# A change to a kernel

A Trainium2 kernel in raw Bass. Each change is traced through the code before it is run; then its result is given, and at the end why.

## The inputs

From the reference program:

~~~python
D_MODEL = 1024
BATCH = 1
SEQ = 512
DEPTH = 1
GRID_W = 64
CTX_LEN = 256
RET_HEADS = 4
RET_DK = 128
RET_DV = 128
RET_CHUNK = 128
GLA_HEADS = 4
GLA_DK = 64
GLA_DV = 128
GLA_RANK = 16
GLA_TAU = 16.0
GLA_CHUNK = 64
RET_WIDTH = RET_HEADS * RET_DV
GLA_WIDTH = GLA_HEADS * GLA_DV
D_MIX = RET_WIDTH + GLA_WIDTH
D_FF = 2816
N_MOD = 9
ROPE_BASE = 10000.0
EPS = 1e-6
IN_WIDTHS = (RET_HEADS * RET_DK, RET_HEADS * RET_DK, RET_WIDTH, RET_WIDTH,
             GLA_HEADS * GLA_DK, GLA_HEADS * GLA_DK, GLA_WIDTH, GLA_WIDTH, GLA_RANK, GLA_RANK)
IN_COLS = sum(IN_WIDTHS)
IN_SPLITS = tuple(int(v) for v in np.cumsum(IN_WIDTHS)[:-1])
N_ATTN_HEADS = 8
HEAD_DIM = 64
ATTN_WIDTH = N_ATTN_HEADS * HEAD_DIM
N_RG_BLOCKS = 8
RG_WIDTH = 512
RG_BLOCK = RG_WIDTH // N_RG_BLOCKS
MIX_WIDTH = ATTN_WIDTH + RG_WIDTH
IN_COLS_2 = 3 * ATTN_WIDTH + 2 * RG_WIDTH
DILATED_PATTERNS = ((128, 1), (512, 4), (2048, 16))
BAND_BLOCK = 64
ROPE_THETA = 10000.0
CONV_WIDTH = 4
RG_C = 8.0
def setup_inputs(seed=0):
    out = dict(first_inputs(seed))
    for name, value in second_inputs(seed + 1).items():
        if name != "x":
            out[name + "_2"] = value
    return out
def setup_inputs(seed=0):
    import zlib
    import numpy as np
    out = dict(_drawn_inputs(seed))
    spreads = {}
    factors = {'norm1_w': 5.843,
     'ret_norm_w': 6.61,
     'gla_norm_w': 6.976,
     'norm3_w': 6.271,
     'rg_a_b_2': 8.0,
     'rg_x_b_2': 8.0,
     'norm_cross_g_2': 8.0,
     'norm_mem_g_2': 6.988,
     'norm_mlp_g_2': 5.491}
    for name, (base, spread) in spreads.items():
        noise = np.random.default_rng([zlib.crc32(name.encode()), seed]).standard_normal(out[name].shape)
        drawn = base * np.exp(spread * noise) if base else spread * noise
        out[name] = jnp.asarray(drawn.astype(out[name].dtype))
    for name, factor in factors.items():
        out[name] = (out[name] * factor).astype(out[name].dtype)
    return out
~~~

## The kernel

This version passes the check below. Parts that the changes do not touch are left out, as marked.

~~~python
import math
from contextlib import ExitStack
import numpy as np
import concourse.bass as bass
from concourse import mybir
P = 128
D = 1024
KC = D // P
LAT, CTX = 512, 256
TOK = LAT + CTX
HALF = TOK // 2
DFF = 2816
FF = DFF // P
FF_GROUPS = (8, 8, 6)
assert sum(FF_GROUPS) == FF
DFF2 = 4096
NMOD = 9
EPS = 1e-6
RING = 4
PANEL = KC * P
ADA_RING = 3
ADA_PE = 16
ADA_COLS = ADA_PE * P
# ... lines 24 to 42 stand in the diff
P_FFN1 = 0
P_WIN = P_FFN1 + N_FFN1
L1_OUTS = len(L1_SIZES) * KC
P_WOUT = P_WIN + 28
# ... lines 47 to 54 left out
VEC_WIDTHS = dict(norm1_w=8, norm2_w=8, norm3_w=8, final_norm_w=8, norm_mix_g_2=8, norm_cross_g_2=8, norm_mem_g_2=8,
                  norm_mlp_g_2=8, norm_final_g_2=8, ada_b=72, ret_norm_w=4, gla_norm_w=4, gla_gate_b_f=2,
                  gla_gate_b_b=2, conv_b_2=4, conv_w_2=16, rg_a_b_2=8, rg_x_b_2=8, rg_lambda_2=8)
VEC_AT, _n = {}, 0
for _k, _w in VEC_WIDTHS.items():
    VEC_AT[_k] = _n
    _n += _w
N_VEC = _n
# ... lines 63 to 92 left out
def build(nc, x_t, ctx_t, cond, ada_t, vecs, panels, lr_w, gate_w, decays, rope_grid, u_tab, level_masks, diag2, ident_h,
# ... lines 94 to 97 left out
    with ExitStack() as stack:
# ... lines 99 to 102 left out
        R_RAW, R_HI, R_LO, R_XL, R_XC, R_H, R_G = 0, 16 * KB, 32 * KB, 48 * KB, 64 * KB, 72 * KB, 120 * KB
        R_TMP, R_ADA, R_VEC = 168 * KB, 180 * KB, 202 * KB
# ... lines 105 to 114 left out
        g1_hi = at("g1_hi", 4 * TOK, R_G, f32r)
# ... lines 116 to 126 left out
        prod = at("prod", 2 * TOK, R_TMP + 6 * KB)
# ... lines 128 to 135 left out
        mods = at("mods", 2 * NMOD * KC, R_VEC + 800)
        scales = at("scales", 5 * KC, R_VEC + 1408)
        gates = at("gates", 4 * KC, R_VEC + 1664)
# ... lines 139 to 237 left out
        ada_used = sem("ada_used")
# ... lines 239 to 245 left out
        silu_done, up_evac, ghi_done, g_ready, down_evac = (sem(n) for n in ("silu_done", "up_evac", "ghi_done", "g_ready", "down_evac"))
# ... lines 247 to 304 left out
        def vcol(name, j=0, n=1):
            return vec[:, VEC_AT[name] + j:VEC_AT[name] + j + n]
        def mod(row, part):
            c = (row * NMOD + part) * KC
            return mods[:, c:c + KC]
        class Norm:
            def __init__(self, n, T, A, B, last=False):
                self.n, self.T, self.A, self.B, self.last = n, T, A, B, last
                self.xn0 = {4: 3, 7: 4}.get(n, n) * KC
# ... lines 314 to 322 left out
        def md(row, part):
            return lambda kc: mods[:, (row * NMOD + part) * KC + kc:(row * NMOD + part) * KC + kc + 1]
        def vc(name):
            return lambda kc: vcol(name, kc)
        norms = [Norm(0, TOK, (sc(0), sc(1)), (md(0, 0), md(1, 0))),
                 Norm(1, TOK, (sc(2), sc(3)), (md(0, 3), md(1, 3))),
                 Norm(2, LAT, (sc(4),), (md(0, 6),)),
                 Norm(3, LAT, (vc("final_norm_w"),), None, True),
                 Norm(4, LAT, (sc(0),), None),
                 Norm(5, LAT, (vc("norm_cross_g_2"),), None),
                 Norm(6, LAT, (vc("norm_mlp_g_2"),), None),
                 Norm(7, LAT, (vc("norm_final_g_2"),), None, True)]
        H_BEFORE = [sum(8 for m in norms[:n] if not m.last) for n in range(9)]
        def hidden_groups():
            f, rows = 0, []
            f = FF
            for layer, (p0, T, sizes, gated) in ((1, (P_FFN2, LAT, FF_GROUPS, True)), (2, (P_MLP, LAT, (8,) * 4, False))):
                p, o = p0, L1_OUTS + (KC, 6 * KC)[layer - 1]
                for n, g in enumerate(sizes):
# ... lines 342 to 347 left out
        GROUPS = hidden_groups()
        squares = [prod[:, 0:TOK], act_a[:, TOK:2 * TOK]]
        def ada_rows(k):
            return 2 * min(k, ADA_BOTH) + max(k - ADA_BOTH, 0)
# ... lines 352 to 362 stand in the diff
            return 4 * (m % 2) + 1
        def bank_y(m):
            return 4 * (m % 2) + 2
        def bank_z(m):
            return 4 * (m % 2) + 3
        def raw_block(m, row, half):
            c = (pair_panel(m) + row) % RING * PANEL + half * 512
# ... lines 370 to 381 left out
        def outputs_of(A):
            return (o_hi, o_lo) if A is SELF else (co_hi, co_lo)
        def attention_items(heads, q, k, v, dk, keys, n0, p0, s0):
            return dict(heads=heads, q=q, k=k, v=v, dk=dk, keys=keys, n0=n0, h0=p0, s0=s0, n=heads * LT)
# ... lines 386 to 391 left out
        def prob_cols(A, hd):
            if A is SELF:
# ... lines 394 to 397 left out
        def item(A, n):
            if A is SELF:
# ... lines 400 to 406 left out
        WIN_BANK = {n: 2 * (first % RING) for n, (_, first, _) in enumerate(WIN)}
# ... lines 408 to 417 left out
        def _(sp):
# ... lines 419 to 435 left out
            def ada_load(k):
                j = (k - ADA_PE) % ADA_RING
                if k >= ADA_PE + ADA_RING:
                    sp.wait_ge(ada_used, ada_rows(k - ADA_RING + 1))
                sp.dma_start(ada_w[:, j * D:(j + 1) * D], ada_t[k]).then_inc(ada_ready[j], 16)
            def first_panel(p):
                s = p % RING
# ... lines 443 to 452 stand in the diff
                    ada_load(k)
                late = [k for k in ADA_OF[st] if k - ADA_RING in ADA_OF[st]]
                for k in ADA_OF[st]:
                    if k not in late:
                        ada_load(k)
# ... lines 458 to 467 left out
        def _(pool):
# ... lines 469 to 494 left out
            def low_operand(m, j):
                if j < 6:
                    pool.wait_ge(s_hi, 6 * m + j + 1)
                else:
                    pool.wait_ge(hi_done, pair_panel(m) + 2)
# ... lines 500 to 504 left out
            low_part(0, 0)
            low_part(1, 1)
            pool.wait_ge(h_ready, KC)
# ... lines 508 to 514 stand in the diff
                    low_part(d, L1_DOWN[n] + d)
            with pool.Fori(P_WIN // RING, P_WOUT // RING) as i:
                for s in range(RING):
                    low_part(s, i * RING + s)
# ... lines 519 to 527 left out
        def _(act):
            chain = [0]
            def link(ins):
                chain[0] += 1
                ins.then_inc(act_chain, 1)
                act.wait_ge(act_chain, chain[0])
            def round_panel(s, turn, p_done=None):
                act.wait_ge(raw_ready[s], turn * 16)
                if p_done is not None:
# ... lines 537 to 539 left out
            def round_ahead(p0, i, c):
                q = p0 + c + 2
                round_panel(q % RING, i + (q // RING + 1), i * RING + (q - RING))
            def square(m, kc):
                if m.n == 0:
                    act.wait_ge(x_loaded, 32)
                else:
                    act.wait_ge(down_evac, x_final(m.n) + kc + 1)
# ... lines 548 to 553 left out
            def scaled_hi(m, kc):
                act.wait_ge(down_evac, x_final(m.n) + kc + 1)
# ... lines 556 to 560 left out
            def square_both(kc):
# ... lines 562 to 564 left out
                plain, scaled = (act_a[:, 0:LAT], prod[:, TOK:TOK + LAT]) if kc == 0 else (a[:, 0:LAT] for a in squares)
                act.activation(plain, x, ACT.Square).then_inc(sq_ready, 1)
                act.activation(scaled, x, ACT.Square, scale=vcol("final_norm_w", kc)).then_inc(sq_ready, 1)
# ... lines 568 to 573 left out
            def memory_hi():
                for kc in range(KC):
                    act.activation(h_hi[:, KC * LAT + kc * CTX:KC * LAT + (kc + 1) * CTX], x_ctx[:, kc * CTX:(kc + 1) * CTX], ACT.Copy,
                                   scale=vcol("norm_mem_g_2", kc)).then_inc(mem_hi, 1)
# ... lines 578 to 583 left out
            def norm(m):
# ... lines 585 to 594 left out
                for kc in range(KC):
                    act.wait_ge(xn_ready, m.xn0 + kc + 1)
                    b = (kc % 2) * TOK
                    for j, (_, n, c0, _) in enumerate(m.segs()):
                        o = h_hi[:, m.at(kc, c0):m.at(kc, c0) + n]
                        if m.B is None:
                            ins = act.activation(o, prod[:, b + c0:b + c0 + n], ACT.Copy)
                        else:
                            ins = act.activation(o, prod[:, b + c0:b + c0 + n], ACT.Identity, bias=m.B[j](kc))
                    ins.then_inc(hhi_done, 1)
                    if m.n == 0:
                        for j, (_, n, c0, _) in enumerate(m.segs()):
                            ins = act.activation(h32[kc][:, c0:c0 + n], prod[:, b + c0:b + c0 + n], ACT.Identity, bias=m.B[j](kc))
# ... lines 608 to 610 left out
            def hidden_up(G):
# ... lines 612 to 614 left out
                def hidden(i, early=False):
                    for u in range(f_per):
# ... lines 617 to 622 left out
                        if not G["gated"]:
                            act.wait_ge(up_evac, f + 3)
                            act.activation(prod[:, b:b + T], act_a[:, b:b + T], ACT.Square)
                            act.activation(g_hi[:, ds(fo, T)], act_a[:, b:b + T], ACT.Square).then_inc(ghi_done, 1)
                            continue
                        act.wait_ge(panel_done, done(G["p_up"] + i * RING + u * per_f))
                        act.wait_ge(up_evac, f + 1)
# ... lines 630 to 632 left out
                        act.wait_ge(up_evac, f + 3)
                        act.activation(g_hi[:, ds(fo, T)], prod[:, b:b + T], ACT.Copy).then_inc(ghi_done, 1)
# ... lines 635 to 639 left out
            def first_rounded(f):
                act.wait_ge(panel_done, done(2 * f))
                act.wait_ge(up_evac, f + 2)
                act.activation(columns_of(act_a, 0, TOK), outputs(4 * (f % 2), TOK), ACT.Silu).then_inc(silu_done, 1)
                for c in range(2):
                    q = 2 * f + 4 + c
                    round_panel(q % RING, q // RING + 1, q - RING)
                if f == 0:
                    act.wait_ge(t_sums, 4)
                    for j in range(4):
                        act.activation(t_hi[j][:, :], t32[j][:, :], ACT.Copy).then_inc(t_rounded, 1)
                act.wait_ge(up_evac, f + 3)
                act.activation(g1_hi[:, f * TOK:(f + 1) * TOK], prod[:, 0:TOK], ACT.Copy).then_inc(ghi_done, 1)
            def round_operand(m, j):
                p = pair_panel(m)
                if j in (0, 5):
# ... lines 656 to 662 stand in the diff
                else:
                    act.wait_ge(panel_done, done(p - 1))
                ins = act.activation(half_slot(whi, j), operand(m, j), ACT.Copy)
                if j < 6:
                    ins.then_inc(s_hi, 1)
                else:
                    ins.then_inc(hi_done, 2)
            def round_next(m, j):
                if not last_pair(m):
                    round_operand(m + 1, j)
                    return
                d = {1: 0, 3: 1, 5: 2, 6: 3}.get(j)
                if d is not None:
                    q = L1_DOWN[pair_group(m)] + d
                    round_panel(q % RING, q // RING + 1)
            def pair_products(m):
# ... lines 679 to 694 left out
                act.activation(v, y, ACT.Copy).then_inc(seeded, 1)
                round_next(m, 4)
                act.wait_ge(prod_done, 6 * m + 6)
                round_next(m, 5)
# ... lines 699 to 705 stand in the diff
                act.activation(g1_hi[:, c + HALF:c + TOK], v, ACT.Copy).then_inc(ghi_done, 1)
            def first_layer():
                for f in range(L1_SIZES[0]):
                    first_rounded(f)
                act.wait_ge(panel_done, done(L1_DOWN[0] - 1))
                for e in range(2):
                    act.activation(late_halves(h_hi, e), t4[e][:, :].rearrange("p (k n) -> p k n", k=2), ACT.Copy).then_inc(t4_rounded, 1)
# ... lines 713 to 723 stand in the diff
                for o in range(2, KC):
                    square(norms[1], o)
            def hidden_down(G):
                if G["last"]:
# ... lines 728 to 732 left out
            def outputs_and_squares(p0, m):
# ... lines 734 to 737 left out
                for o in range(KC):
                    q = p0 + o + 2
# ... lines 740 to 763 left out
            def gate_step(n):
# ... lines 765 to 769 left out
                elif 2 <= n < 6:
# ... lines 771 to 774 left out
                    for b in range(2):
                        ins = act.activation(gate_y[:, b * HALF:(b + 1) * HALF], bank(1 + 4 * hp + 2 * b, HALF), ACT.Identity,
                                             bias=vcol(("gla_gate_b_f", "gla_gate_b_b")[d], hp))
# ... lines 778 to 781 left out
            def round_for(p0, p1, first, n_p):
                for q in range(p0 + first + (2 if first == 0 else 3), min(p0 + first + n_p + 3, p1 + 2)):
                    round_panel(q % RING, q // RING + 1, q - RING)
            def projected(n, b):
# ... lines 786 to 791 left out
                elif kind in ("rk", "gk"):
# ... lines 793 to 795 left out
                elif kind == "gq":
                    j = first - 22
                    act.activation(gq[:, j * LAT:(j + 1) * LAT], bank(b), ACT.Copy, scale=64 ** -0.5).then_inc(win_evac, 1)
                elif kind in ("rg", "gg"):
# ... lines 800 to 903 left out
            def unit_copy(hp, u):
                for m in (-1,) if u == 2 else (MASKED, TOP - 1, TOP) if u == TOP else ():
# ... lines 906 to 912 left out
                    for a in range(2):
# ... lines 914 to 916 left out
                        elif m == MASKED:
# ... lines 918 to 922 left out
                        elif m == TOP:
# ... lines 924 to 948 left out
            def input_projection2():
# ... lines 950 to 952 left out
                for n, (kind, first, n_p) in enumerate(WIN2):
                    if kind == "v":
                        for c, step in enumerate((None, 1, 2, None)):
# ... lines 956 to 971 left out
                    elif kind == "y":
# ... lines 973 to 975 left out
                    elif kind in ("u", "ck"):
                        pass
                    else:
# ... lines 979 to 981 left out
                        for t, vb in enumerate(V_BANKS[kind]):
# ... lines 983 to 993 left out
            def rg_step(c, step):
                rg_r, rg_i = rg_rs[c % 2], rg_is[c % 2]
                if step == 0:
# ... lines 997 to 999 left out
                    for z in range(2):
                        sl = slice(z * LAT, (z + 1) * LAT)
                        act.activation(rg_r[:, sl], bank(1 + 4 * z), ACT.Sigmoid, bias=vcol("rg_a_b_2", 4 * z + c))
                        ins = act.activation(rg_i[:, sl], bank(3 + 4 * z), ACT.Sigmoid, bias=vcol("rg_x_b_2", 4 * z + c))
                    ins.then_inc(rg_sig, 1)
                elif step == 1:
# ... lines 1006 to 1015 left out
            def exponential(A, n):
# ... lines 1017 to 1019 left out
                if A is CROSS:
                    act.wait_ge(a_trans, N - P_BUFS + 1)
                row = prob_row(N, A["keys"])
                src = row if A is SELF else bank(SCORE_BANKS[n % 4], A["keys"])
                it = item(A, n)[1]
                act.activation(row, src, ACT.Exp, bias=stat[:, sl:sl + 1],
                               scale=float(A["dk"]) ** -0.5 if A is SELF else r_cols[:, it:it + 1],
# ... lines 1027 to 1034 left out
            def merged(A, c):
                act.wait_ge(a_values, 2 * c + 2 if A is SELF else A["h0"] + c + 1)
# ... lines 1037 to 1072 left out
            link(act.activation(lsig[:, 8:16], vcol("rg_lambda_2", 0, 8), ACT.Copy))
# ... lines 1074 to 1094 left out
            for G in GROUPS[0:3]:
# ... lines 1096 to 1099 left out
                elif G["n"] == 1:
# ... lines 1101 to 1108 left out
            for c, q in enumerate(range(P_CO + 2, P_CO + 6)):
# ... lines 1110 to 1126 left out
        def _(dve):
            chain = [0]
            def link(ins):
                chain[0] += 1
                ins.then_inc(dve_chain, 1)
                dve.wait_ge(dve_chain, chain[0])
            def ada_products(k, w, rows, rows_done):
                for r in range(rows):
                    dve.wait_ge(ada_used, rows_done + r)
                    dve.scalar_tensor_tensor(out=ada_prod[:, :], in0=w, scalar=1.0, in1=cond_b[:, r * D:(r + 1) * D], op0=ALU.mult,
                                             op1=ALU.mult, accum_out=mods[:, r * NMOD * KC + k:r * NMOD * KC + k + 1]).then_inc(ada_used, 1)
            def ada_chunk(k):
                s = (k - ADA_PE) % ADA_RING
                dve.wait_ge(ada_ready[s], ((k - ADA_PE) // ADA_RING + 1) * 16)
                ada_products(k, ada_w[:, s * D:(s + 1) * D], 2 if k < ADA_BOTH else 1, ada_rows(k))
            def add_bias(parts, rows):
                n = (parts[1] - parts[0]) * KC
                for r in range(rows):
                    c = (r * NMOD + parts[0]) * KC
                    link(dve.tensor_tensor(mods[:, c:c + n], mods[:, c:c + n], vcol("ada_b", parts[0] * KC, n), ALU.add))
            def norm_scale(j, row, part, w):
                link(dve.scalar_tensor_tensor(scales[:, j * KC:(j + 1) * KC], mod(row, part), 1.0, vcol(w, 0, KC), ALU.add, ALU.mult))
            def add_squares(m, kc):
                if kc == KC - 1 and m.apart:
                    dve.sem_inc(sum_done, 1)
                    return
                dve.wait_ge(sq_ready, m.n * KC + kc + 1)
                if kc >= 2:
                    dve.wait_ge(sum_done, m.n * (KC - 1) + kc - 1)
                dve.tensor_tensor(act_a[:, 0:m.T], act_a[:, 0:m.T], squares[kc % 2][:, 0:m.T], ALU.add).then_inc(sum_done, 1)
            def add_both(kc):
# ... lines 1158 to 1161 left out
                dve.tensor_tensor(prod[:, TOK:TOK + LAT], prod[:, TOK:TOK + LAT], squares[1][:, 0:LAT], ALU.add).then_inc(sum_done, 1)
# ... lines 1163 to 1184 left out
            def norm(m):
# ... lines 1186 to 1188 left out
                for kc in range(KC + 1):
                    if kc < KC:
# ... lines 1191 to 1193 left out
                        for j, (xs, n, c0, _) in enumerate(m.segs()):
                            o = xs[:, kc * n:(kc + 1) * n] if m.last else prod[:, b + c0:b + c0 + n]
# ... lines 1196 to 1198 left out
                    if kc > 0 and not m.last:
# ... lines 1200 to 1203 left out
                        for j, (_, n, c0, _) in enumerate(m.segs()):
                            sl = slice(m.at(k, c0), m.at(k, c0) + n)
                            src = prod[:, b + c0:b + c0 + n]
                            if m.B is None:
# ... lines 1208 to 1213 left out
            def mix_weights():
                dve.tensor_tensor(scales[:, 0:KC], vcol("final_norm_w", 0, KC), vcol("norm_mix_g_2", 0, KC), ALU.mult)
# ... lines 1216 to 1219 left out
            def memory_lo():
                for kc in range(KC):
                    dve.wait_ge(mem_hi, kc + 1)
                    sl, src = slice(KC * LAT + kc * CTX, KC * LAT + (kc + 1) * CTX), x_ctx[:, kc * CTX:(kc + 1) * CTX]
                    ins = dve.scalar_tensor_tensor(h_lo[:, sl], src, vcol("norm_mem_g_2", kc), h_hi[:, sl].bitcast(f32), ALU.mult, ALU.subtract)
# ... lines 1225 to 1228 left out
            def final_rows():
                dve.wait_ge(rstd_ready, 5)
                for kc in range(KC):
                    x = x_lat[:, kc * LAT:(kc + 1) * LAT]
                    dve.scalar_tensor_tensor(x, x, vcol("final_norm_w", kc), bank(3), ALU.mult, ALU.mult).then_inc(xn_ready, 1)
            def hidden_up(G):
# ... lines 1235 to 1237 left out
                with dve.Fori(0, G["g"] // f_per) as i:
                    for u in range(f_per):
# ... lines 1240 to 1245 left out
                        if G["gated"]:
                            dve.tensor_tensor(columns_of(prod, b, T), columns_of(act_a, b, T), outputs(4 * u + 2, T), ALU.mult).then_inc(up_evac, 1)
                        else:
                            dve.scalar_tensor_tensor(act_a[:, b:b + T], outputs(2 * u, T), 0.0, r_rows[:, :], ALU.max, ALU.mult)\
                                .then_inc(up_evac, 1)
                        dve.wait_ge(ghi_done, f + 1)
                        fo = (i * f_per + u) * TOK
                        dve.tensor_tensor(g_lo[:, ds(fo, T)], prod[:, b:b + T], g_hi[:, ds(fo, T)].bitcast(f32), ALU.subtract)\
# ... lines 1254 to 1262 stand in the diff
                    link(dve.tensor_tensor(d1, b1[:, HALF:TOK], b1[:, 0:HALF], ALU.subtract))
                    dve.tensor_tensor(d3, b2[:, HALF:TOK], b1[:, HALF:TOK], ALU.subtract)
                    link(dve.tensor_tensor(d2, b2[:, HALF:TOK], d1, ALU.subtract))
                    dve.tensor_tensor(d4, b2[:, 0:HALF], d2, ALU.subtract).then_inc(t_sums, 1)
            def token_low(j):
                dve.wait_ge(t_rounded, j + 1)
                dve.tensor_tensor(t_lo[j][:, :], t32[j][:, :], t_hi[j][:, :].bitcast(f32), ALU.subtract).then_inc(t_ready, 1)
            def first_output(f):
                dve.wait_ge(panel_done, done(2 * f + 1))
                dve.wait_ge(silu_done, f + 1)
                dve.tensor_tensor(columns_of(prod, 0, TOK), columns_of(act_a, 0, TOK), outputs(4 * (f % 2) + 2, TOK), ALU.mult).then_inc(up_evac, 1)
                dve.wait_ge(ghi_done, f + 1)
                sl = slice(f * TOK, (f + 1) * TOK)
                dve.tensor_tensor(g1_lo[:, sl], prod[:, 0:TOK], g1_hi[:, sl].bitcast(f32), ALU.subtract).then_inc(g_ready, 1)
            def weight_sums(m, part):
                a11, a12, a21, a22 = (raw_block(m, r, c) for r, c in ((0, 0), (0, 1), (1, 0), (1, 1)))
                if part == 0:
                    p = pair_panel(m)
# ... lines 1281 to 1286 left out
                elif part == 1:
                    dve.wait_ge(s_lo, 6 * m + 1)
                    dve.wait_ge(s_made, 4 * m + 2)
                    dve.tensor_tensor(a11, a21, a11, ALU.subtract).then_inc(s_made, 1)
                else:
                    dve.wait_ge(s_lo, 6 * m + 4)
# ... lines 1293 to 1299 stand in the diff
                dve.tensor_tensor(v, v, up_b[:, HALF:TOK], ALU.mult).then_inc(up_evac, 1)
                dve.wait_ge(g1_rounded, m + 1)
                dve.tensor_tensor(g1_lo[:, c:c + HALF], x, g1_hi[:, c:c + HALF].bitcast(f32), ALU.subtract)
                dve.wait_ge(ghi_done, f + 1)
                dve.tensor_tensor(g1_lo[:, c + HALF:c + TOK], v, g1_hi[:, c + HALF:c + TOK].bitcast(f32), ALU.subtract).then_inc(g_ready, 1)
# ... lines 1305 to 1315 left out
            def first_down(n, o):
                c, q = o % RING, L1_DOWN[n] + o // 2
                if o % 2 == 0:
                    dve.wait_ge(out_half, 4 * n + o // 2 + 1)
                else:
                    dve.wait_ge(panel_done, done(q))
                dve.wait_ge(down_evac, n * KC + o + 1)
# ... lines 1323 to 1330 stand in the diff
                for d in range(4):
                    if ada[d] is not None:
                        ada_chunk(ada[d])
                    if d == 1 and nxt is not None:
                        weight_sums(nxt, 1)
                    if d == 3 and nxt is not None:
# ... lines 1337 to 1370 stand in the diff
                        .then_inc(t4_ready, 1)
# ... lines 1372 to 1380 stand in the diff
                        for k in ada[:1]:
                            ada_chunk(k)
                        if not last_pair(m):
                            weight_sums(m + 1, 1)
# ... lines 1385 to 1391 stand in the diff
                def output(o, c):
                    dve.wait_ge(panel_done, done(G["p_down"] + o))
                    dve.wait_ge(down_evac, G["o0"] + o + 1)
                    if G["gated"]:
                        ins = add(x_lat[:, ds(o * LAT, LAT)], bank(2 * c), gates[:, ds(o + 3 * KC, 1)])
# ... lines 1397 to 1399 left out
                    ins.then_inc(down_evac, 1)
# ... lines 1401 to 1404 left out
                if G["last"]:
                    for o in range(KC):
# ... lines 1407 to 1409 left out
                        elif o:
                            add_squares(norms[(3, 7)[G["layer"] - 1]], o)
# ... lines 1412 to 1433 left out
            def residual(p0, o0, gate, m):
                for o in range(KC):
                    dve.wait_ge(panel_done, done(p0 + o))
                    dve.wait_ge(down_evac, o0 + o + 1)
                    dst = x_lat[:, o * LAT:(o + 1) * LAT]
                    if gate is None:
                        ins = dve.tensor_tensor(dst, bank(2 * (o % RING)), dst, ALU.add)
                    else:
                        ins = dve.scalar_tensor_tensor(dst, bank(2 * (o % RING)), gates[:, gate * KC + o:gate * KC + o + 1], dst, ALU.mult, ALU.add)
                    ins.then_inc(down_evac, 1)
                    if m.late:
                        dve.wait_ge(down_evac, x_final(m.n) + o + 1)
                        scaled_lo(m, o)
                    if o:
                        add_squares(m, o)
            def head_norm_step(j, t):
# ... lines 1450 to 1453 left out
                elif t == 3:
                    dve.wait_ge(spread_ready, j + 1)
                    dve.wait_ge(o_copied, j + 1)
                    link(dve.scalar_tensor_tensor(o_sb[:, :], o_sb[:, :], vcol("ret_norm_w", j), bank(7), ALU.mult, ALU.mult))
                elif t == 4:
# ... lines 1459 to 1566 left out
            def gla():
# ... lines 1568 to 1612 left out
                def pair_scaled(hp):
# ... lines 1614 to 1617 left out
                    for a in range(2):
                        j = 2 * hp + a
                        o = o_pair[a][:, :]
                        link(dve.scalar_tensor_tensor(o, o, vcol("gla_norm_w", j), bank(NORM_BANKS[a]) if hp else f_pair[a][:, :], ALU.mult, ALU.mult))
# ... lines 1622 to 1719 left out
            def attention(A):
                if A is SELF:
                    dve.wait_ge(bias_loaded, 16)
                scale = float(A["dk"]) ** -0.5
                for n in range(A["n"] + 1):
                    N = A["n0"] + n
                    if n < A["n"]:
# ... lines 1727 to 1732 left out
                        if A is SELF:
# ... lines 1734 to 1738 left out
                        factor = -scale if A is SELF else r_cols[:, LT + item(A, n)[1]:LT + item(A, n)[1] + 1]
# ... lines 1740 to 1747 left out
                    if A is SELF and n % 8 == 6 and n >= 16:
                        low_output(A, n // 8 - 2)
                    if A is CROSS and n % LT == LT - 1 and n >= LT:
                        low_output(A, n // LT - 1)
                for c in range(2 if A is SELF else HEADS - 1, HEADS):
# ... lines 1753 to 1758 left out
            def rg_convolution(c):
                dve.wait_ge(win2_evac, c + 1)
                u_in, o = ru[:, c * LAT:(c + 1) * LAT], uc[:, c * LAT:(c + 1) * LAT]
                w = [vcol("conv_w_2", 4 * k + c) for k in range(4)]
                link(dve.tensor_scalar(o, u_in, w[2], vcol("conv_b_2", c), ALU.mult, ALU.add))
# ... lines 1764 to 1795 left out
            dve.sem_inc(up_evac, 2)
            dve.sem_inc(g_ready, 2)
            dve.sem_inc(down_evac, KC)
# ... lines 1799 to 1801 left out
            dve.sem_inc(ada_used, 2 * ADA_PE)
            for kc in range(1, KC):
                add_squares(norms[0], kc)
            token_factors(norms[0])
            dve.wait_ge(ada_mods, 1)
            for r in range(2):
                c = r * NMOD * KC
                src = bank(4).rearrange("p (q j x) -> p j q x", q=4, j=ADA_TILES)[:, :, :, r]
                link(dve.tensor_tensor(mods[:, c:c + ADA_PE].rearrange("p (j q) -> p j q", q=4), src,
                                       vcol("ada_b", 0, ADA_PE).rearrange("p (j q) -> p j q", q=4), ALU.add))
            norm_scale(0, 0, 1, "norm1_w")
# ... lines 1813 to 1826 stand in the diff
            gla()
            residual(P_WOUT, L1_OUTS, 2, norms[2])
            norm(norms[2])
            mix_weights()
            for G in GROUPS[0:3]:
# ... lines 1832 to 1838 left out
                elif G["n"] == 1:
# ... lines 1840 to 1849 left out
            for c in range(RING):
                dve.wait_ge(panel_done, done(P_CO + c))
                for o in (2 * c, 2 * c + 1):
                    dve.wait_ge(down_evac, L1_OUTS + 5 * KC + o + 1)
                    dst = x_lat[:, o * LAT:(o + 1) * LAT]
                    dve.tensor_tensor(dst, bank(o), dst, ALU.add).then_inc(down_evac, 1)
                for o in (2 * c, 2 * c + 1):
                    dve.wait_ge(down_evac, x_final(6) + o + 1)
                    scaled_lo(norms[6], o)
                for o in (2 * c, 2 * c + 1):
                    if o:
                        add_squares(norms[6], o)
# ... lines 1862 to 1868 left out
        def _(pe):
# ... lines 1870 to 1873 left out
            def panel_product(s, banks, act_hi, act_lo, cols, n_k=KC, ready=None, off=0, at_=h_at):
                for kc in range(n_k):
                    if ready is not None:
# ... lines 1877 to 1879 left out
                    for j, (wt, a) in enumerate(order):
# ... lines 1881 to 1884 left out
            def first_pair(p0, banks, h_base, cols, at_=h_at, hi=h_hi, lo=h_lo, late=None):
                for c in range(2):
                    pe.wait_ge(lo_done, p0 + c + 1)
                for kc in range(KC):
                    pe.wait_ge(h_ready, h_base + kc + 1)
                    for c in range(2):
                        w = slice(c * PANEL + kc * P, c * PANEL + (kc + 1) * P)
                        for j, (wt, a) in enumerate(((whi, hi), (whi, lo), (wlo, hi))):
# ... lines 1893 to 1897 left out
                    if late is not None and kc == (3 if late.n == 4 else 4):
                        late_stats(late)
            def late_stats(m):
                pe.wait_ge(sum_done, (m.n + 1) * (KC - 1))
                if m.n == 4:
                    for t in range(2 * LT):
                        src = act_a[:, t * P:(t + 1) * P] if t < LT else prod[:, TOK + (t - LT) * P:TOK + (t - LT + 1) * P]
# ... lines 1905 to 1963 left out
            def rounded_first(s, cols, at_):
                pe.wait_ge(hi_done, s + 1)
                for part, (wt, acts) in enumerate(((whi, (h_hi, h_lo)), (wlo, (h_hi,)))):
                    if part:
                        pe.wait_ge(lo_done, s + 1)
                    for kc in range(KC):
                        w = slice(s * PANEL + kc * P, s * PANEL + (kc + 1) * P)
                        for j, a in enumerate(acts):
# ... lines 1972 to 1975 left out
            def first_product(m, j):
                p = pair_panel(m)
# ... lines 1978 to 1982 left out
                for kc in range(4):
# ... lines 1984 to 1990 left out
                    for e, (wt, a) in enumerate(((whi, a_hi), (whi, a_lo), (wlo, a_hi))):
                        ins = pe.matmul(out, wt[:, w], a, start=j in (0, 1) and kc == 0 and e == 0, stop=kc == 3 and e == 2,
                                        skip_group_check=True)
                if j < 6:
                    ins.then_inc(prod_done, 1)
                else:
# ... lines 1997 to 2004 stand in the diff
                    pe.wait_ge(t_ready, 4)
                first_product(m, 0)
                first_product(m, 1)
# ... lines 2008 to 2017 left out
            def first_down(n):
                g, f_end = L1_SIZES[n], sum(L1_SIZES[:n + 1])
                def chunk(d, e, kc):
                    w = slice(d * PANEL + e * 512 + kc * P, d * PANEL + e * 512 + (kc + 1) * P)
                    for j, (wt, a) in enumerate(((whi, g1_hi), (whi, g1_lo), (wlo, g1_hi))):
# ... lines 2023 to 2026 left out
                for d in range(4):
                    pe.wait_ge(lo_done, L1_DOWN[n] + d + 1)
# ... lines 2029 to 2037 left out
                    if d > 1:
                        pe.wait_ge(down_evac, KC + n * KC + 2 * (d - 2) + 2)
# ... lines 2040 to 2046 left out
            def first_layer():
# ... lines 2048 to 2050 left out
                for p in range(3, L1_DOWN[0]):
                    pe.wait_ge(lo_done, p + 1)
                    if p % 2 == 0:
                        pe.wait_ge(up_evac, p // 2 + 1)
# ... lines 2055 to 2061 stand in the diff
                cols = halves(G["T"])
                at_ = h_at
                per_f = 2 if G["gated"] else 1
                f_per = RING // per_f
                def panel(i, s):
                    u = s // per_f
                    if s % per_f == 0:
                        pe.wait_ge(up_evac, G["f0"] + i * f_per + u + 1)
                        pe.wait_ge(down_evac, G["o0"] + KC - (2 if u == 0 else 0))
                    pe.wait_ge(lo_done, G["p_up"] + i * RING + s + 1)
                    panel_product(s, 2 * s, h_hi, h_lo, cols, at_=at_).then_inc(panel_done, 1)
                if G["n"] == 0:
                    if G["layer"] == 2:
                        pe.wait_ge(down_evac, x_final(6) + 3)
# ... lines 2076 to 2084 left out
            def hidden_down(G):
                cols = halves(G["T"])
                f_end = G["f0"] + G["g"] + 2
                with pe.Fori(0, KC // RING) as i:
                    for c in range(RING):
                        pe.wait_ge(up_evac, f_end - (1 if c < 2 else 0))
                        pe.wait_ge(down_evac, G["o0"] + i * RING + c + RING + 1)
# ... lines 2092 to 2111 left out
            def gate_step(n):
                if n == 1:
                    pe.wait_ge(lr_lo_done, 1)
                    for kc in range(KC):
                        w = slice(kc * LR_COLS, (kc + 1) * LR_COLS)
                        for j, (wt, a) in enumerate(((lr_hi, h_hi), (lr_hi, h_lo), (lr_lo, h_hi))):
# ... lines 2118 to 2121 left out
                elif 2 <= n < 6:
# ... lines 2123 to 2131 left out
                elif n == 7:
                    pe.wait_ge(gate_act, 4)
            def project(n, b0, last_use):
# ... lines 2135 to 2137 left out
                free = max(last_use.get(b, 0) for b in (banks[0:2] if kind == "gv" else banks))
# ... lines 2139 to 2199 left out
            def gla():
                pe.wait_ge(win_evac, len(WIN))
                def unit(hp, u):
# ... lines 2203 to 2214 left out
                    elif v == -1:
                        pe.wait_ge(unit_act, 4 * hp + 1)
                    elif v < MASKED:
# ... lines 2218 to 2281 left out
            def input_projection2():
                pe.wait_ge(down_evac, x_final(4) + 6)
# ... lines 2284 to 2286 left out
                for n, (kind, first, n_p) in enumerate(WIN2[2:], 2):
# ... lines 2288 to 2293 left out
                    free = max(last_use.get(b, 0) for b in banks)
# ... lines 2295 to 2310 left out
            def scores(A, n):
                hd, it = item(A, n)
                if A is SELF:
                    pe.wait_ge(rope2_done, 4 + hd // 2 + 1)
                j, r = (hd // 2, slice(64 * (hd % 2), 64 * (hd % 2) + 64)) if A is SELF else (hd, slice(0, P))
                if n >= 4:
                    pe.wait_ge(a_max if A is SELF else a_exp, A["n0"] + n - 3)
# ... lines 2318 to 2377 left out
            def cross_queries():
                pe.wait_ge(down_evac, x_final(5) + 6)
# ... lines 2380 to 2391 left out
            def residual(p0, o0, a_hi, a_lo, n_k, ready):
                with pe.Fori(0, KC // RING) as i:
                    for c in range(RING):
                        pe.wait_ge(down_evac, o0 + i * RING + c + RING + 1)
                        pe.wait_ge(lo_done, p0 + i * RING + c + 1)
# ... lines 2397 to 2430 left out
def shape_tables():
# ... lines 2432 to 2435 left out
    for p, d in enumerate(rotary_order(2, 32)):
# ... lines 2437 to 2447 left out
def window_tables():
# ... lines 2449 to 2452 left out
    times = sum(((i - j) % dil == 0) & (abs(i - j) <= window // 2) for window, dil in ((128, 1), (512, 4), (2048, 16)))
# ... lines 2454 to 2456 left out
def kernel(**inputs):
# ... lines 2458 to 2491 left out
    for g in L1_SIZES:
# ... lines 2493 to 2548 left out
    for z in range(2):
        for g, name in enumerate(("rg_a_w_2", "rg_x_w_2")):
# ... lines 2551 to 2555 left out
    for d, name in enumerate(("gla_gate_w_f", "gla_gate_w_b")):
# ... lines 2557 to 2559 left out
    arrays = {
# ... lines 2561 to 2563 left out
        "ada_t": np.ascontiguousarray(a["ada_w"][0].T.reshape(NMOD * KC, P, D)),
# ... lines 2565 to 2584 left out
~~~

## The check

Each version is built for the chip and then run in the instruction-level simulator with its race detector on. The run must end, and the outputs must be finite and agree with the reference within bounds. A version can fail by a data race, a semaphore race, a deadlock, NaN or inf, wrong values, a read of memory that it has not written, or a refusal by the build. The simulator fills memory that was never written with NaN and refuses most reads of bytes that still belong to an earlier tile.

## Change 1, to the kernel above

~~~diff
--- before.py
+++ after.py
@@ -24,19 +24,20 @@
 ADA_TILES = ADA_COLS // 512
 ADA_BOTH = 40
 N_FFN = sum(2 * g + KC for g in FF_GROUPS)
-L1_SIZES = (4, 4, 4, 4, 4, 2)
+L1_SIZES = (4, 4, 4, 4, 2, 4)
 assert sum(L1_SIZES) == FF
-L1_UP = [12 * n for n in range(len(L1_SIZES))]
-L1_DOWN = [12 * n + 2 * g for n, g in enumerate(L1_SIZES)]
+L1_UP = [sum(2 * g + 4 for g in L1_SIZES[:n]) for n in range(len(L1_SIZES))]
+L1_DOWN = [L1_UP[n] + 2 * g for n, g in enumerate(L1_SIZES)]
+PAIR0 = [sum(L1_SIZES[1:n]) for n in range(len(L1_SIZES))]
 N_FFN1 = L1_DOWN[-1] + 4
 PAIRS = FF - L1_SIZES[0]
 STAGES = [("f", f) for f in range(L1_SIZES[0])] + [("d", 0)]
 for _n in range(1, len(L1_SIZES)):
-    STAGES += [("m", 4 * (_n - 1) + _u) for _u in range(L1_SIZES[_n])] + [("d", _n)]
+    STAGES += [("m", PAIR0[_n] + _u) for _u in range(L1_SIZES[_n])] + [("d", _n)]
 ADA_OF = {}
 _k = ADA_PE
 for _s in STAGES:
-    _c = 2 if _s[0] == "f" or _s[0] == "m" and _s[1] < 16 else 4 if _s[0] == "d" and 1 <= _s[1] <= 4 else 0
+    _c = 2 if _s[0] != "d" else 4 if 1 <= _s[1] <= 3 else 0
     ADA_OF[_s] = list(range(_k, _k + _c))
     _k += _c
 assert _k == NMOD * KC
@@ -352,11 +353,13 @@
         def x_final(n):
             return L1_OUTS + {1: 0, 2: 1, 3: 4, 4: 4, 5: 5, 6: 6, 7: 10}[n] * KC
         def pair_group(m):
-            return 1 + m // 4
+            return max(n for n in range(1, len(L1_SIZES)) if PAIR0[n] <= m)
+        def pair_unit(m):
+            return m - PAIR0[pair_group(m)]
         def pair_panel(m):
-            return L1_UP[pair_group(m)] + 2 * (m % 4)
+            return L1_UP[pair_group(m)] + 2 * pair_unit(m)
         def last_pair(m):
-            return m % 4 == L1_SIZES[pair_group(m)] - 1
+            return pair_unit(m) == L1_SIZES[pair_group(m)] - 1
         def bank_x(m):
             return 4 * (m % 2)
         def bank_v(m):
@@ -443,10 +446,19 @@
                 if p >= RING:
                     sp.wait_ge(lo_done, p - RING + 1)
                     sp.dma_start(raw[:, s * PANEL:(s + 1) * PANEL], panels[p]).then_inc(raw_ready[s], 16)
+            for p in range(2 * L1_SIZES[0]):
+                first_panel(p)
+                for k in {3: (0, 1, 2), 5: (3, 4), 7: (5, 6)}.get(p, ()):
+                    ada_load(ADA_PE + k)
+            first_panel(L1_DOWN[0])
+            first_panel(L1_DOWN[0] + 1)
+            ada_load(ADA_PE + 7)
+            first_panel(L1_DOWN[0] + 2)
+            first_panel(L1_DOWN[0] + 3)
             late = []
-            for st in STAGES:
+            for st in STAGES[L1_SIZES[0] + 1:]:
                 kind, n = st
-                p0 = 2 * n if kind == "f" else L1_DOWN[n] if kind == "d" else pair_panel(n)
+                p0 = L1_DOWN[n] if kind == "d" else pair_panel(n)
                 for p in range(p0, p0 + (4 if kind == "d" else 2)):
                     first_panel(p)
                 for k in late:
@@ -508,7 +520,7 @@
             for p in range(2, L1_UP[1]):
                 low_part(p % RING, p)
             for n in range(1, len(L1_SIZES)):
-                for m in range(4 * (n - 1), 4 * (n - 1) + L1_SIZES[n]):
+                for m in range(PAIR0[n], PAIR0[n] + L1_SIZES[n]):
                     for j in range(7):
                         low_operand(m, j)
                 for d in range(4):
@@ -656,7 +668,7 @@
                     act.wait_ge(raw_ready[(p + (j > 0)) % RING], (p // RING + 1) * 16)
                 elif j != 3:
                     act.wait_ge(s_made, 4 * m + {1: 1, 4: 2, 2: 3, 6: 4}[j])
-                if m % 4 == 0:
+                if pair_unit(m) == 0:
                     act.wait_ge(panel_done, done(p - 4 + j // 2))
                 elif j < 6:
                     act.wait_ge(prod_done, 6 * (m - 1) + j + 1)
@@ -699,7 +711,7 @@
                 act.wait_ge(panel_done, done(pair_panel(m) + 1))
                 act.activation(v, v, ACT.Silu).then_inc(silu_done, 1)
                 round_next(m, 6)
-                c = m % 4 * TOK
+                c = pair_unit(m) * TOK
                 act.wait_ge(p1_made, m + 1)
                 act.activation(g1_hi[:, c:c + HALF], x, ACT.Copy).then_inc(g1_rounded, 1)
                 act.wait_ge(up_evac, L1_SIZES[0] + m + 3)
@@ -713,11 +725,11 @@
                 for j in range(7):
                     round_operand(0, j)
                 for n in range(1, len(L1_SIZES)):
-                    for m in range(4 * (n - 1), 4 * (n - 1) + L1_SIZES[n]):
+                    for m in range(PAIR0[n], PAIR0[n] + L1_SIZES[n]):
                         pair_products(m)
                     if n + 1 < len(L1_SIZES):
                         for j in range(7):
-                            round_operand(4 * n, j)
+                            round_operand(PAIR0[n + 1], j)
                 for c in range(2):
                     round_panel((P_WIN + c) % RING, (P_WIN + c) // RING + 1, P_WIN + c - RING)
                     square(norms[1], c)
@@ -1254,9 +1266,9 @@
                             .then_inc(g_ready, 1)
             def add(dst, src, gate):
                 return dve.scalar_tensor_tensor(dst, src, gate, dst, ALU.mult, ALU.add)
-            def token_differences():
+            def token_differences(j0, j1):
                 dve.wait_ge(h32_done, KC)
-                for j in range(4):
+                for j in range(j0, j1):
                     b1, b2 = h32[j], h32[j + 4]
                     d1, d3, d2 = (t32[j][:, q * HALF:(q + 1) * HALF] for q in range(3))
                     d4 = t4[j // 2][:, j % 2 * HALF:(j % 2 + 1) * HALF]
@@ -1293,7 +1305,7 @@
                     dve.wait_ge(s_made, 4 * m + 3)
                     dve.tensor_tensor(a12, a12, a11, ALU.subtract).then_inc(s_made, 1)
             def pair_tail(m):
-                c = m % 4 * TOK
+                c = pair_unit(m) * TOK
                 x, v = bank(bank_x(m), HALF), bank(bank_v(m), HALF)
                 f = L1_SIZES[0] + m
                 dve.wait_ge(silu_done, f + 1)
@@ -1323,8 +1335,17 @@
                 add(x_lat[:, o * LAT:o * LAT + HALF], bank(2 * c, HALF), gates[:, o:o + 1])
                 add(x_lat[:, o * LAT + HALF:(o + 1) * LAT], bank(2 * c + 1, LAT - HALF), gates[:, o:o + 1])
                 add(x_ctx[:, o * CTX:(o + 1) * CTX], bank(2 * c + 1, CTX, LAT - HALF), gates[:, o + KC:o + KC + 1]).then_inc(down_evac, 1)
+            def second_norm_vectors():
+                dve.wait_ge(ada_used, ada_rows(NMOD * KC))
+                add_bias((3, 9), 1)
+                link(dve.tensor_tensor(mods[:, 72 + 24:72 + 40], mods[:, 72 + 24:72 + 40], vcol("ada_b", 24, 16), ALU.add))
+                norm_scale(2, 0, 4, "norm2_w")
+                norm_scale(3, 1, 4, "norm2_w")
+                norm_scale(4, 0, 7, "norm3_w")
+                link(dve.tensor_copy(gates[:, 2 * KC:3 * KC], mod(0, 5)))
+                link(dve.tensor_scalar(gates[:, 3 * KC:4 * KC], mod(0, 8), 0.5, None, ALU.mult))
             def group_outputs(n):
-                nxt = 4 * n if n + 1 < len(L1_SIZES) else None
+                nxt = PAIR0[n + 1] if n + 1 < len(L1_SIZES) else None
                 ada = ADA_OF["d", n] + [None] * 4
                 if nxt is not None:
                     weight_sums(nxt, 0)
@@ -1337,34 +1358,36 @@
                         weight_sums(nxt, 2)
                     for o in (2 * d, 2 * d + 1):
                         first_down(n, o)
-                        if n + 1 == len(L1_SIZES) and o:
-                            add_squares(norms[1], o)
+                        if nxt is None and o > 1:
+                            add_squares(norms[1], o - 1)
+                    if nxt is None and d == 1:
+                        second_norm_vectors()
+                if nxt is None:
+                    add_squares(norms[1], KC - 1)
             def first_layer():
-                token_differences()
+                a = ADA_PE
+                token_differences(0, 2)
                 dve.wait_ge(cond_ready, 1)
-                for f in range(L1_SIZES[0]):
-                    a, b = ADA_OF["f", f]
-                    ada_chunk(a)
-                    if f == 0:
-                        first_output(f)
-                        ada_chunk(b)
-                        token_low(0)
-                        token_low(1)
-                    elif f == 1:
-                        first_output(f)
-                        ada_chunk(b)
-                        token_low(2)
-                        token_low(3)
-                    elif f == 2:
-                        ada_chunk(b)
-                        first_output(f)
-                    else:
-                        ada_chunk(b)
-                        dve.wait_ge(ada_used, ada_rows(24))
-                        add_bias((2, 3), 2)
-                        for r in range(2):
-                            link(dve.tensor_scalar(gates[:, r * KC:(r + 1) * KC], mod(r, 2), 0.5, None, ALU.mult))
-                        first_output(f)
+                ada_chunk(a)
+                first_output(0)
+                token_differences(2, 4)
+                ada_chunk(a + 1)
+                token_low(0)
+                ada_chunk(a + 2)
+                first_output(1)
+                token_low(1)
+                ada_chunk(a + 3)
+                token_low(2)
+                ada_chunk(a + 4)
+                first_output(2)
+                token_low(3)
+                for k in range(5, 8):
+                    ada_chunk(a + k)
+                dve.wait_ge(ada_used, ada_rows(24))
+                add_bias((2, 3), 2)
+                for r in range(2):
+                    link(dve.tensor_scalar(gates[:, r * KC:(r + 1) * KC], mod(r, 2), 0.5, None, ALU.mult))
+                first_output(3)
                 for e in range(2):
                     dve.wait_ge(t4_rounded, e + 1)
                     dve.tensor_tensor(late_halves(h_lo, e), t4[e][:, :].rearrange("p (k n) -> p k n", k=2), late_halves(h_hi, e).bitcast(f32), ALU.subtract)\
@@ -1372,9 +1395,9 @@
                 dve.wait_ge(t4_ready, 2)
                 group_outputs(0)
                 for n in range(1, len(L1_SIZES)):
-                    for m in range(4 * (n - 1), 4 * (n - 1) + L1_SIZES[n]):
+                    for m in range(PAIR0[n], PAIR0[n] + L1_SIZES[n]):
                         ada = ADA_OF["m", m]
-                        if m % 4:
+                        if pair_unit(m):
                             pair_tail(m - 1)
                         if not last_pair(m):
                             weight_sums(m + 1, 0)
@@ -1385,7 +1408,7 @@
                         for k in ada[1:]:
                             ada_chunk(k)
                         pair_sums_of(m)
-                    pair_tail(4 * (n - 1) + L1_SIZES[n] - 1)
+                    pair_tail(PAIR0[n] + L1_SIZES[n] - 1)
                     group_outputs(n)
             def hidden_down(G):
                 T = G["T"]
@@ -1813,14 +1836,6 @@
             norm_scale(1, 1, 1, "norm1_w")
             norm(norms[0])
             first_layer()
-            dve.wait_ge(ada_used, ada_rows(NMOD * KC))
-            add_bias((3, 9), 1)
-            link(dve.tensor_tensor(mods[:, 72 + 24:72 + 40], mods[:, 72 + 24:72 + 40], vcol("ada_b", 24, 16), ALU.add))
-            norm_scale(2, 0, 4, "norm2_w")
-            norm_scale(3, 1, 4, "norm2_w")
-            norm_scale(4, 0, 7, "norm3_w")
-            link(dve.tensor_copy(gates[:, 2 * KC:3 * KC], mod(0, 5)))
-            link(dve.tensor_scalar(gates[:, 3 * KC:4 * KC], mod(0, 8), 0.5, None, ALU.mult))
             norm(norms[1])
             input_projection()
             retention()
@@ -1997,8 +2012,8 @@
                     ins.then_inc(panel_done, 2)
             def first_products(m):
                 n = pair_group(m)
-                if m % 4 < 2:
-                    pe.wait_ge(down_evac, KC * n + (6 if m % 4 == 0 else 8))
+                if pair_unit(m) < 2:
+                    pe.wait_ge(down_evac, KC * n + (6 if pair_unit(m) == 0 else 8))
                 else:
                     pe.wait_ge(g_ready, L1_SIZES[0] + m - 2 + 3)
                 if m == 0:
@@ -2055,7 +2070,7 @@
                     panel_product(p % RING, 2 * (p % RING), h_hi, h_lo, cols, at_=hidden_at).then_inc(panel_done, 1)
                 first_down(0)
                 for n in range(1, len(L1_SIZES)):
-                    for m in range(4 * (n - 1), 4 * (n - 1) + L1_SIZES[n]):
+                    for m in range(PAIR0[n], PAIR0[n] + L1_SIZES[n]):
                         first_products(m)
                     first_down(n)
             def hidden_up(G, h_base):
~~~

### Trace

Step 1. The diff, hunk by hunk.
- Constants: `L1_SIZES` becomes (4,4,4,4,2,4); `L1_UP` and `L1_DOWN` are formed by sums; `PAIR0` is new; `STAGES` and `ADA_OF` are re-dealt.
- `pair_group`, `pair_unit`, `last_pair`: index maps of pairs to groups and panels.
- SP: the f stages and d0 are unrolled by hand (`first_panel`, `ada_load`), and the loop starts at `STAGES[L1_SIZES[0] + 1:]`.
- Pool, ACT and PE loops: `PAIR0[n]` replaces `4 * (n - 1)`, and `pair_unit(m)` replaces `m % 4` (panel waits, `g1_hi` columns, `down_evac` thresholds).
- DVE `token_differences(j0, j1)`: writes `t32`, `t4`, increments `t_sums`.
- DVE `pair_tail`: column base of `g1_hi`/`g1_lo`.
- DVE `second_norm_vectors`: moved into the last `group_outputs`; `add_squares` runs one output later.
- DVE `first_layer`: new order of differences, chunks, outputs and `token_low`.

Step 2. Index tables. The group lengths 2g+4 are 12,12,12,12,8,12. `L1_UP` = 0,12,24,36,48,56 and `L1_DOWN` = 8,20,32,44,52,64. `N_FFN1` = 68, as before. `PAIR0` = 0,0,4,8,12,14. Pair 13 gives group 4, unit 1, panel 50; pair 14 gives group 5, unit 0, panel 56; pair 17 gives panel 62. Every group starts on a multiple of 4, so the ring slots keep their places, and pair 14 is even, so `bank_x` starts at 0 as in other groups.

Step 3. Chunk count. The f stages take 8, the 18 m stages 36, and d1 to d3 take 12: 56 in all, from 16 to 72. `assert _k == NMOD * KC` holds. `ADA_OF["d", 4]` is empty, and `+ [None] * 4` supplies four entries for the loop over d.

Step 4. Group boundary on PE and ACT. For m=14, `pe.wait_ge(down_evac, KC * n + 6)` is 46: 8 initial, 32 from groups 0 to 3 and 6 of group 4. ACT waits `done(p - 4 + j // 2)` with p=56, so panels 52 to 55, which are group 4's down panels. For m=16, `g_ready` is awaited at 4+14+3 = 21, which is 2 initial plus 19 outputs, the last of them pair 14. These agree. The lines of `first_product` and `weight_sums` that are left out cannot be tested.

Step 5. SP order. Panels 4 and 5 wait on `lo_done` 1 and 2. Loads 16, 17, 18 need no wait. Load 19 waits `ada_rows(17)` and load 20 `ada_rows(18)`; they come after panel 5. Then come panels 6 and 7, loads 21 and 22, panels 8 and 9, load 23, panels 10 and 11. Slot reuse is guarded by `ada_used`. Could SP starve DVE's first output? Its product into `prod` needs panels 0 and 1 only, which this stretch does not load (`if p >= RING`). SP is not the first blocker, but from load 20 on it depends on DVE reaching chunk 17.

Step 6. DVE `first_layer`, run by hand. `token_differences(0, 2)` waits `h32_done`, runs j=0 and j=1, and each ends in `.then_inc(t_sums, 1)`; `t_sums` = 2. Then `cond_ready`, and `ada_chunk(16)`, whose load had no wait. Next is `first_output(0)`: it waits `done(1)` and `silu_done` 1, multiplies into `prod` and increments `up_evac` from 2 to 3. Then it executes `dve.wait_ge(ghi_done, f + 1)`, that is `ghi_done` >= 1. Only after this call returns does DVE reach `token_differences(2, 4)`.

Step 7. Who gives `ghi_done` its first increment? ACT in `first_rounded(0)`. Its order is: `panel_done` and `up_evac` 2, `Silu` with `silu_done` = 1, `round_panel` for panels 4 and 5, and then

`if f == 0:` / `act.wait_ge(t_sums, 4)`

followed by four copies into `t_hi`, then `act.wait_ge(up_evac, f + 3)` and the `g1_hi` copy with `.then_inc(ghi_done, 1)`. The diff changes nothing in this function. ACT therefore needs `t_sums` = 4 before it can signal `ghi_done`.

Step 8. Is there another source of either count? The printed increments of `t_sums` are one per j in `token_differences`, so j=0,1 give 2 and no more. The consumer thresholds for `ghi_done` are `f + 1` with f from 0, matching one increment per hidden tile and no initial credit; the printed credits are `up_evac` 2, `g_ready` 2, `down_evac` KC and `ada_used` 2 * ADA_PE. Lines 1799 to 1801 are left out, but a credit there would make each `f + 1` wait stand one tile early. In the old order all four differences preceded `first_output(0)`, so `t_sums` stood at 4 before DVE blocked. The reordering removes that.

Step 9. Does panel rounding unblock anything? `round_panel` of 4 and 5 needs panels 0 and 1 done and their raw loads, which SP issues before its first `ada_used` wait. ACT passes it and stops at `t_sums`. The cycle is: DVE in `first_output(0)` waits for `ghi_done`; ACT waits for `t_sums` 4; the remaining two increments sit behind DVE's wait. The engines execute their own streams in order, so neither can skip ahead. SP then stalls at load 20 (chunk 17 not consumed), and PE runs out of rounded panels.

Step 10. Remaining places. `second_norm_vectors` sits after d=1 of group 5. Its chunks end with pair 17 (`ADA_OF["m", 17]`), so `ada_rows(72)` is reachable, and it writes `gates` 2*KC to 4*KC while `first_down` reads columns below 2*KC. The squares lag runs o-1 = 1 to 6 and then 7, covering every index once. `t4` for e=1 is still made before its rounding, had the stream reached it. No fault is seen in these, nor one that strikes before step 9.

Step 11. Weighing. The index re-deal holds in the printed lines. The split of `token_differences` around `first_output(0)` forms a wait cycle between DVE and ACT on every schedule, in the first tile of the first layer and before any output. The forecast is that execution stops there with both engines waiting.

Verdict before the run: it deadlocks (chance of passing: 3 in 100).

### Result

The version deadlocked.

~~~text
DeadlockException: Deadlock detected!
simulate(): machine quiescent with 31 timeline(s) still parked — deadlock:
  core 0 I-1071: parked on SemWait { wait: SyncWait { sync_type: semaphore, id: 216, ant_name: Some("t_sums"), wait_mode: sem_ge_imm, wait_value: Some(4), wait_reg: None }, receive_overhead_ns: 8 }
  core 0 I-231: parked on SemWait { wait: SyncWait { sync_type: semaphore, id: 110, ant_name: Some("ada_used"), wait_mode: sem_ge_imm, wait_value: Some(36), wait_reg: None }, receive_overhead_ns: 0 }
  core 0 I-3943: parked on SemWait { wait: SyncWait { sync_type: semaphore, id: 134, ant_name: Some("ghi_done"), wait_mode: sem_ge_imm, wait_value: Some(1), wait_reg: None }, receive_overhead_ns: 7 }
[cut]
~~~

## Trying a fix

Steps 6 to 9 found it: I-3943 is DVE in `first_output(0)` waiting for `ghi_done` 1, I-1071 is ACT waiting for `t_sums` 4, and I-231 is SP at load 20, `ada_rows(18)` = 36. The second differences must precede DVE's wait; splitting ACT's copies rests on unprinted placement.

~~~diff
--- before.py
+++ after.py
@@ -1370,6 +1370,6 @@
                 dve.wait_ge(cond_ready, 1)
                 ada_chunk(a)
+                token_differences(2, 4)
                 first_output(0)
-                token_differences(2, 4)
                 ada_chunk(a + 1)
                 token_low(0)
~~~

All four `t_sums` increments now precede the wait for `ghi_done`, so ACT can round and signal. The differences stay split around `ada_chunk(a)`, and every read of `h32` comes before the first output, as in the passing kernel. No count or space changes. The remaining risk is a fault that the early stop hid: the hand-ordered loads, the moved `second_norm_vectors` or the lagging squares. The printed counts for these agree, so a pass is likely. Chance of passing: 87 in 100.

The patched version passed the check.

The run confirms that the cycle is gone and that no second fault stood behind it in the simulator; the patched version was not run on a chip. The patch cures the fault. It gives up part of the change: the second differences no longer follow the first output, though `ada_chunk(a)` still splits them. The cause's "must precede DVE's wait" is too strong: in the order of the waits, ACT's `act.wait_ge(t_sums, 4)` in `first_rounded` is another place to mend. Whether `h32` and `t32` could then be used that late rests on lines left out.

## Why change 1 failed

Each engine runs its own stream in order, so an increment that stands behind a wait cannot help to meet it. The cycle itself is read from the printed lines. The Trainium skill's "Debugging Trainium Hangs" names an unsatisfiable set of semaphore waits as a usual cause of kernel-level hangs. Before change 1 one call made all four differences ahead of `first_output(0)`. A chip would hang too (not run).

The trace in hindsight. Steps 6 and 7 decided it, and both hold. Step 5's account of SP also matches the run. Step 8 argued around left-out lines about a hidden `ghi_done` credit; the parked wait for 1 settles that none arrived. Step 4 left `first_product` and `weight_sums` untested, and step 10 cleared the later vectors and squares from printed lines only. The failing run stopped before both; the patched version keeps those index and order changes and supports them in the simulator, though no run tested them alone.

To carry over. When increments come to stand behind a wait on another engine, as when a producer loop is split around such a wait, count the increments made before that wait and compare them with what the other engine demands before it sends the awaited signal.
